# Reordering of the value-transpose, input-unit half, head and intra events in the mLSTM part of the recurrent schedule

A Trainium2 kernel in raw Bass, reviewed for correctness before it was run.

## The reference

~~~python
import jax
import jax.numpy as jnp
from jax import lax
import numpy as np
D_MODEL = 1024
BATCH = 1
SEQ = 256
DEPTH = 2
DEC_BATCH = 1
DEC_SEQ = 64
PAST_LEN = 256
CHUNK = 64
D_PLE = 256
N_ATT = (DEPTH + 1) // 2
N_REC = DEPTH // 2
HEAD_DIM = 64
FOX_HEADS = 8
Q_BLOCK = 128
SWA_HEADS = 8
SWA_KV_HEADS = 2
SWA_GROUP = SWA_HEADS // SWA_KV_HEADS
WINDOW = 128
WINDOW_CHUNKS = WINDOW // CHUNK
ML_HEADS = 4
ML_QK = 128
ML_V = 256
D_FF = 4096
CONV_W = 3
EPS = 1e-6
NEG = -1e30
ATT_SIZES = (FOX_HEADS * HEAD_DIM, FOX_HEADS * HEAD_DIM, FOX_HEADS * HEAD_DIM, FOX_HEADS, SWA_HEADS * HEAD_DIM, SWA_KV_HEADS * HEAD_DIM, SWA_KV_HEADS * HEAD_DIM)
REC_SIZES = (ML_HEADS * ML_QK, ML_HEADS * ML_QK, ML_HEADS * ML_V, ML_HEADS, ML_HEADS, ML_HEADS * ML_V)
ATT_IN = 3 * FOX_HEADS * HEAD_DIM + FOX_HEADS + SWA_HEADS * HEAD_DIM + 2 * SWA_KV_HEADS * HEAD_DIM
REC_IN = 2 * ML_HEADS * ML_QK + 2 * ML_HEADS * ML_V + 2 * ML_HEADS
ATT_OUT = (FOX_HEADS + SWA_HEADS) * HEAD_DIM
REC_OUT = ML_HEADS * ML_V
kernel_name = 'hybrid_fox_swa_mlstm_stream_step'
def rmsnorm(x, g):
    xf = x.astype(jnp.float32)
    y = xf * lax.rsqrt(jnp.mean(xf * xf, axis=-1, keepdims=True) + EPS)
    return (y * g.astype(jnp.float32)).astype(x.dtype)
def split_cols(z, sizes):
    idx, acc = [], 0
    for s in sizes[:-1]:
        acc += s
        idx.append(acc)
    return jnp.split(z, idx, axis=-1)
def fox_block(q, k, v, fq, fk, qpos, kpos):
    s = jnp.einsum('bqhd,bkhd->bhqk', q, k, preferred_element_type=jnp.float32) * (HEAD_DIM ** -0.5)
    s = s + (jnp.transpose(fq, (0, 2, 1))[..., :, None] - jnp.transpose(fk, (0, 2, 1))[..., None, :])
    s = jnp.where(kpos[None, :] <= qpos[:, None], s, NEG)
    w = jax.nn.softmax(s, axis=-1)
    return jnp.einsum('bhqk,bkhd->bqhd', w.astype(v.dtype), v)
def fox_prompt(q, k, v, logf):
    b, S, h, d = q.shape
    nb = S // Q_BLOCK
    F = jnp.cumsum(logf, axis=1)
    pos = jnp.arange(S)
    qb = jnp.swapaxes(q.reshape(b, nb, Q_BLOCK, h, d), 0, 1)
    fb = jnp.swapaxes(F.reshape(b, nb, Q_BLOCK, h), 0, 1)
    pb = pos.reshape(nb, Q_BLOCK)
    o = lax.map(lambda a: fox_block(a[0], k, v, a[1], F, a[2], pos), (qb, fb, pb))
    return jnp.swapaxes(o, 0, 1).reshape(b, S, h, d)
def fox_sample(q, k, v, logf, ck, cv, clogf):
    P, S = ck.shape[1], q.shape[1]
    k_all = jnp.concatenate([ck.astype(k.dtype), k], axis=1)
    v_all = jnp.concatenate([cv.astype(v.dtype), v], axis=1)
    F = jnp.cumsum(jnp.concatenate([clogf.astype(jnp.float32), logf], axis=1), axis=1)
    return fox_block(q, k_all, v_all, F[:, P:], F, P + jnp.arange(S), jnp.arange(P + S))
def sink_attend(q, k, v, sink, valid):
    s = jnp.einsum('bnqhgd,bnkhd->bnhgqk', q, k, preferred_element_type=jnp.float32) * (HEAD_DIM ** -0.5)
    s = jnp.where(valid[None, :, None, None, None, :], s, NEG)
    sk = sink.astype(jnp.float32)[None, None, :, :, None, None]
    m = jnp.maximum(jnp.max(s, axis=-1, keepdims=True), sk)
    e = jnp.exp(s - m)
    w = e / (jnp.sum(e, axis=-1, keepdims=True) + jnp.exp(sk - m))
    return jnp.einsum('bnhgqk,bnkhd->bnqhgd', w.astype(v.dtype), v)
def swa_prompt(q, k, v, sink):
    b, S = q.shape[:2]
    nc = S // CHUNK
    qc = q.reshape(b, nc, CHUNK, SWA_KV_HEADS, SWA_GROUP, HEAD_DIM)
    def band(a):
        ac = a.reshape(b, nc, CHUNK, SWA_KV_HEADS, HEAD_DIM)
        ap = jnp.pad(ac, ((0, 0), (WINDOW_CHUNKS, 0), (0, 0), (0, 0), (0, 0)))
        return jnp.concatenate([ap[:, j:j + nc] for j in range(WINDOW_CHUNKS + 1)], axis=2)
    key_chunk = jnp.arange(nc)[:, None] - WINDOW_CHUNKS + (jnp.arange((WINDOW_CHUNKS + 1) * CHUNK) // CHUNK)[None, :]
    o = sink_attend(qc, band(k), band(v), sink, key_chunk >= 0)
    return o.reshape(b, S, SWA_HEADS * HEAD_DIM)
def swa_sample(q, k, v, sink, ck, cv):
    b, S = q.shape[:2]
    rows = ck.shape[1]
    k_all = jnp.concatenate([ck.astype(k.dtype), k], axis=1)
    v_all = jnp.concatenate([cv.astype(v.dtype), v], axis=1)
    valid = jnp.ones((1, k_all.shape[1]), dtype=bool)
    o = sink_attend(q[:, None], k_all[:, None], v_all[:, None], sink, valid)
    return o.reshape(b, S, SWA_HEADS * HEAD_DIM), k_all[:, -rows:], v_all[:, -rows:]
def att_mixer(h, w_in, fox_fb, swa_sink, w_out, fox_cache, swa_cache):
    b, S, _ = h.shape
    qa, ka, va, fa, qb, kb, vb = split_cols(h @ w_in, ATT_SIZES)
    qa = qa.reshape(b, S, FOX_HEADS, HEAD_DIM)
    ka = ka.reshape(b, S, FOX_HEADS, HEAD_DIM)
    va = va.reshape(b, S, FOX_HEADS, HEAD_DIM)
    logf = jax.nn.log_sigmoid(fa.astype(jnp.float32) + fox_fb.astype(jnp.float32))
    qb = qb.reshape(b, S, SWA_KV_HEADS, SWA_GROUP, HEAD_DIM)
    kb = kb.reshape(b, S, SWA_KV_HEADS, HEAD_DIM)
    vb = vb.reshape(b, S, SWA_KV_HEADS, HEAD_DIM)
    sink = swa_sink.reshape(SWA_KV_HEADS, SWA_GROUP)
    if fox_cache is None:
        oa = fox_prompt(qa, ka, va, logf)
        ob = swa_prompt(qb, kb, vb, sink)
        rows = min(WINDOW, S)
        swa_state = (kb[:, S - rows:], vb[:, S - rows:])
    else:
        oa = fox_sample(qa, ka, va, logf, fox_cache[0], fox_cache[1], fox_cache[2])
        ob, sk, sv = swa_sample(qb, kb, vb, sink, swa_cache[0], swa_cache[1])
        swa_state = (sk, sv)
    out = jnp.concatenate([oa.reshape(b, S, FOX_HEADS * HEAD_DIM), ob], axis=-1) @ w_out
    return out, (ka, va, logf.astype(h.dtype)), swa_state
def mlstm_chunk(state, inp):
    C, n, m = state
    q, k, v, ig, lf = inp
    L = q.shape[1]
    bt = jnp.transpose(jnp.cumsum(lf, axis=1), (0, 2, 1))
    it = jnp.transpose(ig, (0, 2, 1))
    causal = jnp.tril(jnp.ones((L, L), dtype=bool))
    log_d = jnp.where(causal, bt[..., :, None] - bt[..., None, :] + it[..., None, :], NEG)
    log_s = bt + m[..., None]
    m_t = jnp.maximum(log_s, jnp.max(log_d, axis=-1))
    d = jnp.exp(log_d - m_t[..., None])
    s_dec = jnp.exp(log_s - m_t)
    w = jnp.einsum('blhk,bshk->bhls', q, k) * d
    num = jnp.einsum('bhls,bshv->blhv', w, v) + jnp.einsum('bhl,blhk,bhkv->blhv', s_dec, q, C)
    den = jnp.sum(w, axis=-1) + s_dec * jnp.einsum('blhk,bhk->bhl', q, n)
    den = jnp.maximum(jnp.abs(den), jnp.exp(-m_t))
    hh = num / jnp.transpose(den, (0, 2, 1))[..., None]
    m_new = m_t[..., -1]
    g = jnp.exp(bt[..., -1:] - bt + it - m_new[..., None])
    sc = jnp.exp(bt[..., -1] + m - m_new)
    C_new = sc[..., None, None] * C + jnp.einsum('bhs,bshk,bshv->bhkv', g, k, v)
    n_new = sc[..., None] * n + jnp.einsum('bhs,bshk->bhk', g, k)
    return (C_new, n_new, m_new), hh
def mlstm_mixer(h, w_in, ig_b, fg_b, norm_g, w_out, state):
    b, S, _ = h.shape
    f32 = jnp.float32
    q, k, v, ig, fg, og = split_cols(h @ w_in, REC_SIZES)
    q = q.reshape(b, S, ML_HEADS, ML_QK).astype(f32)
    k = k.reshape(b, S, ML_HEADS, ML_QK).astype(f32) * (ML_QK ** -0.5)
    v = v.reshape(b, S, ML_HEADS, ML_V).astype(f32)
    ig = ig.astype(f32) + ig_b.astype(f32)
    lf = jax.nn.log_sigmoid(fg.astype(f32) + fg_b.astype(f32))
    if state is None:
        nc = S // CHUNK
        def to_chunks(a):
            return jnp.swapaxes(a.reshape((b, nc, CHUNK) + a.shape[2:]), 0, 1)
        init = (jnp.zeros((b, ML_HEADS, ML_QK, ML_V), f32), jnp.zeros((b, ML_HEADS, ML_QK), f32), jnp.zeros((b, ML_HEADS), f32))
        new_state, hs = lax.scan(mlstm_chunk, init, (to_chunks(q), to_chunks(k), to_chunks(v), to_chunks(ig), to_chunks(lf)))
        hh = jnp.swapaxes(hs, 0, 1).reshape(b, S, ML_HEADS, ML_V)
    else:
        st = (state[0].astype(f32), state[1].astype(f32), state[2].astype(f32))
        new_state, hh = mlstm_chunk(st, (q, k, v, ig, lf))
    hh = rmsnorm(hh, norm_g.reshape(ML_HEADS, ML_V)).reshape(b, S, REC_OUT)
    out = (jax.nn.sigmoid(og.astype(f32)) * hh).astype(h.dtype) @ w_out
    return out, (new_state[0].astype(h.dtype), new_state[1].astype(h.dtype), new_state[2].astype(h.dtype))
def conv_ffn(h, w_up, conv_w, conv_b, w_down, conv_state):
    b, S, _ = h.shape
    g, u = jnp.split(h @ w_up, 2, axis=-1)
    hist = jnp.zeros((b, CONV_W - 1, D_FF), g.dtype) if conv_state is None else conv_state.astype(g.dtype)
    gp = jnp.concatenate([hist, g], axis=1)
    gc = conv_b
    for j in range(CONV_W):
        gc = gc + gp[:, j:j + S] * conv_w[j]
    y = (jax.nn.gelu(gc) * u) @ w_down
    return y, gp[:, S:]
def trunk(x, pe, prm, fox_cache, swa_cache, ml_state, conv_state):
    fox_new, swa_new, ml_new, conv_new = [], [], [], []
    for i in range(DEPTH):
        h = rmsnorm(x, prm['ln_mix_pre'][i])
        if i % 2 == 0:
            a = i // 2
            fc = None if fox_cache is None else (fox_cache[0][a], fox_cache[1][a], fox_cache[2][a])
            sc = None if swa_cache is None else (swa_cache[0][a], swa_cache[1][a])
            mix, fs, ss = att_mixer(h, prm['w_att_in'][a], prm['fox_fb'][a], prm['swa_sink'][a], prm['w_att_out'][a], fc, sc)
            fox_new.append(fs)
            swa_new.append(ss)
        else:
            r = i // 2
            st = None if ml_state is None else (ml_state[0][r], ml_state[1][r], ml_state[2][r])
            mix, ms = mlstm_mixer(h, prm['w_rec_in'][r], prm['rec_ig_b'][r], prm['rec_fg_b'][r], prm['rec_norm'][r], prm['w_rec_out'][r], st)
            ml_new.append(ms)
        x = x + rmsnorm(mix, prm['ln_mix_post'][i])
        cst = None if conv_state is None else conv_state[i]
        f, cs = conv_ffn(rmsnorm(x, prm['ln_ffn_pre'][i]), prm['w_ffn_up'][i], prm['ffn_conv_w'][i], prm['ffn_conv_b'][i], prm['w_ffn_down'][i], cst)
        conv_new.append(cs)
        x = x + rmsnorm(f, prm['ln_ffn_post'][i])
        x = x + jax.nn.sigmoid(x @ prm['w_ple_gate'][i]) * (pe[i] @ prm['w_ple'][i])
    def stack(states):
        return tuple(jnp.stack(list(parts)) for parts in zip(*states))
    return x, stack(fox_new), stack(swa_new), stack(ml_new), jnp.stack(conv_new)
def setup_inputs(seed: int = 0) -> dict:
    key = jax.random.key(seed)
    ks = iter(jax.random.split(key, 40))
    def nrm(shape, scale):
        return scale * jax.random.normal(next(ks), shape, jnp.float32)
    swa_rows = min(WINDOW, PAST_LEN)
    return {
        'x_prompt': nrm((BATCH, SEQ, D_MODEL), 1.0),
        'x_sample': nrm((DEC_BATCH, DEC_SEQ, D_MODEL), 1.0),
        'p_prompt': nrm((DEPTH, BATCH, SEQ, D_PLE), 1.0),
        'p_sample': nrm((DEPTH, DEC_BATCH, DEC_SEQ, D_PLE), 1.0),
        'cache_fox_k': nrm((N_ATT, DEC_BATCH, PAST_LEN, FOX_HEADS, HEAD_DIM), 1.0),
        'cache_fox_v': nrm((N_ATT, DEC_BATCH, PAST_LEN, FOX_HEADS, HEAD_DIM), 1.0),
        'cache_fox_logf': jax.nn.log_sigmoid(3.0 + nrm((N_ATT, DEC_BATCH, PAST_LEN, FOX_HEADS), 0.5)),
        'cache_swa_k': nrm((N_ATT, DEC_BATCH, swa_rows, SWA_KV_HEADS, HEAD_DIM), 1.0),
        'cache_swa_v': nrm((N_ATT, DEC_BATCH, swa_rows, SWA_KV_HEADS, HEAD_DIM), 1.0),
        'state_mlstm_c': nrm((N_REC, DEC_BATCH, ML_HEADS, ML_QK, ML_V), 0.1),
        'state_mlstm_n': nrm((N_REC, DEC_BATCH, ML_HEADS, ML_QK), 0.5),
        'state_mlstm_m': nrm((N_REC, DEC_BATCH, ML_HEADS), 1.0),
        'state_ffn_conv': nrm((DEPTH, DEC_BATCH, CONV_W - 1, D_FF), 1.0),
        'ln_mix_pre': 1.0 + nrm((DEPTH, D_MODEL), 0.02),
        'ln_mix_post': 1.0 + nrm((DEPTH, D_MODEL), 0.02),
        'ln_ffn_pre': 1.0 + nrm((DEPTH, D_MODEL), 0.02),
        'ln_ffn_post': 1.0 + nrm((DEPTH, D_MODEL), 0.02),
        'w_att_in': nrm((N_ATT, D_MODEL, ATT_IN), D_MODEL ** -0.5),
        'fox_fb': 2.0 + nrm((N_ATT, FOX_HEADS), 0.5),
        'swa_sink': nrm((N_ATT, SWA_HEADS), 0.5),
        'w_att_out': nrm((N_ATT, ATT_OUT, D_MODEL), ATT_OUT ** -0.5),
        'w_rec_in': nrm((N_REC, D_MODEL, REC_IN), D_MODEL ** -0.5),
        'rec_ig_b': nrm((N_REC, ML_HEADS), 0.1),
        'rec_fg_b': 3.0 + nrm((N_REC, ML_HEADS), 0.5),
        'rec_norm': 1.0 + nrm((N_REC, REC_OUT), 0.02),
        'w_rec_out': nrm((N_REC, REC_OUT, D_MODEL), REC_OUT ** -0.5),
        'w_ffn_up': nrm((DEPTH, D_MODEL, 2 * D_FF), D_MODEL ** -0.5),
        'ffn_conv_w': nrm((DEPTH, CONV_W, D_FF), CONV_W ** -0.5),
        'ffn_conv_b': nrm((DEPTH, D_FF), 0.02),
        'w_ffn_down': nrm((DEPTH, D_FF, D_MODEL), D_FF ** -0.5),
        'w_ple': nrm((DEPTH, D_PLE, D_MODEL), D_PLE ** -0.5),
        'w_ple_gate': nrm((DEPTH, D_MODEL, D_MODEL), D_MODEL ** -0.5),
    }
def reference(x_prompt, x_sample, p_prompt, p_sample, cache_fox_k, cache_fox_v, cache_fox_logf, cache_swa_k, cache_swa_v, state_mlstm_c, state_mlstm_n, state_mlstm_m, state_ffn_conv, ln_mix_pre, ln_mix_post, ln_ffn_pre, ln_ffn_post, w_att_in, fox_fb, swa_sink, w_att_out, w_rec_in, rec_ig_b, rec_fg_b, rec_norm, w_rec_out, w_ffn_up, ffn_conv_w, ffn_conv_b, w_ffn_down, w_ple, w_ple_gate):
    prm = {
        'ln_mix_pre': ln_mix_pre, 'ln_mix_post': ln_mix_post, 'ln_ffn_pre': ln_ffn_pre, 'ln_ffn_post': ln_ffn_post,
        'w_att_in': w_att_in, 'fox_fb': fox_fb, 'swa_sink': swa_sink, 'w_att_out': w_att_out,
        'w_rec_in': w_rec_in, 'rec_ig_b': rec_ig_b, 'rec_fg_b': rec_fg_b, 'rec_norm': rec_norm, 'w_rec_out': w_rec_out,
        'w_ffn_up': w_ffn_up, 'ffn_conv_w': ffn_conv_w, 'ffn_conv_b': ffn_conv_b, 'w_ffn_down': w_ffn_down,
        'w_ple': w_ple, 'w_ple_gate': w_ple_gate,
    }
    y_prompt, p_fox, p_swa, p_ml, p_conv = trunk(x_prompt, p_prompt, prm, None, None, None, None)
    y_sample, s_fox, s_swa, s_ml, s_conv = trunk(
        x_sample, p_sample, prm,
        (cache_fox_k, cache_fox_v, cache_fox_logf),
        (cache_swa_k, cache_swa_v),
        (state_mlstm_c, state_mlstm_n, state_mlstm_m),
        state_ffn_conv)
    return (y_prompt, y_sample,
            p_fox[0], p_fox[1], p_fox[2], p_swa[0], p_swa[1], p_ml[0], p_ml[1], p_ml[2], p_conv,
            s_fox[0], s_fox[1], s_fox[2], s_swa[0], s_swa[1], s_ml[0], s_ml[1], s_ml[2], s_conv)
_drawn_inputs = setup_inputs
def setup_inputs(seed=0):
    import zlib
    import numpy as np
    out = dict(_drawn_inputs(seed))
    spreads = {}
    factors = {'cache_fox_logf': 3.061, 'ln_ffn_post': 2.853, 'swa_sink': 8.0, 'rec_norm': 5.449}
    for name, (base, spread) in spreads.items():
        noise = np.random.default_rng([zlib.crc32(name.encode()), seed]).standard_normal(out[name].shape)
        drawn = base * np.exp(spread * noise) if base else spread * noise
        out[name] = jnp.asarray(drawn.astype(out[name].dtype))
    for name, factor in factors.items():
        out[name] = (out[name] * factor).astype(out[name].dtype)
    return out
~~~

## The kernel before

This version passed the check below.

Parts that the change does not touch are left out, as marked.

~~~python
from contextlib import ExitStack
import concourse.bass as bass
from concourse import mybir
ACT = mybir.ActivationFunctionType
ALU = mybir.AluOpType
F32 = mybir.dt.float32
F32R = mybir.dt.float32r
X = mybir.AxisListType.X
P = 128
D = 1024
KT = D // P
TP, TS = 256, 64
T = TP + TS
CH = 64
FF = 4096
FT = FF // P
PAST = 256
HD = 64
NH = 8
MH, DK, DV = 4, 128, 256
EPS = 1e-6
NEG = -1e30
R = 4
TOK = [(0, 128), (128, 128), (256, 64)]
ATT_COLS = [P * j for j in range(12)] + [1544 + P * j for j in range(6)]
REC_COLS = ([P * j for j in range(8)] + [2056 + P * j for j in range(6)] + [1024 + P * j for j in range(8)]
            + [2056 + P * j for j in (6, 7)])
CHUNKS = [0, 4, 1, 2, 3]
ROWS = [2, 0, 1]
UNITS, at = {}, 0
for l, n_in in ((0, len(ATT_COLS)), (1, len(REC_COLS))):
    for name, n in ((f"in{l}", n_in), (f"out{l}", 8), (f"up{l}", 2 * FT), (f"down{l}", FT), (f"ple{l}", 2), (f"gate{l}", 8)):
        UNITS[name] = at
        at += n
N_UNITS = at
AHEAD = 3
def attention_tasks():
    return [(fox, h, t) for fox in (True, False) for h in range(NH) for t in range(3)]
TASKS = attention_tasks()
SKEW_T, SKEW_V = 3, 5
HALF_AT = [0, 2, 4, 6, 8, 10, 12, 14, 16, 18, 19, 20]
TOK_AT = [1, 2, 3, 21, 24, 25]
OUT_FROM = len(TASKS) - 1
def attention_events():
    out = []
    for i in range(len(TASKS) + SKEW_V):
        if i < len(TASKS):
            out.append(("scores", i))
        if i > SKEW_V and (i - SKEW_V) % 6 == 0:
            out.append(("o_read", (i - SKEW_V) // 6 - 1))
        for n, at in enumerate(HALF_AT):
            if at == i:
                out.append(("half", 12 + n // 2, n % 2))
        if 0 <= i - SKEW_T < len(TASKS):
            out.append(("turn", i - SKEW_T))
        if 0 <= i - SKEW_V:
            out.append(("values", i - SKEW_V))
        for n, at in enumerate(TOK_AT):
            if at == i:
                out.append(("tok", 3 + n))
        if 0 <= i - OUT_FROM < 6:
            out.append(("out", i - OUT_FROM))
    return out
def recurrent_events():
    def halves(i):
        return [("half", i, 0), ("half", i, 1)]
    a, b = halves(5), halves(6)
    out = [("unit", 0), ("stats",), ("unit", 1), ("narrow",), ("unit", 2), ("unit", 3), ("unit", 4), ("gates",),
           a[0], ("sums",), a[1], ("arow",), b[0], ("spread", 0), ("spread", 1), b[1], ("spread", 2), ("unit", 7), ("maxima",), ("unit", 8), ("ktok", 0)]
    out += [("weights",), ("unit", 9), ("ktok", 1), ("unit", 10), ("ktok", 2), ("qk", 0), ("unit", 11), ("wT", 0), ("qk", 1), ("unit", 12), ("wT", 1),
            ("qk", 2), ("unit", 13), ("wT", 2), ("unit", 14), ("unit", 15)]
    out += [("vtok", 0, t) for t in range(3)]
    for h in range(MH):
        a, b = halves(16 + 2 * h), halves(17 + 2 * h)
        out += [a[0], ("add", h, 0), ("inter", h, 0), ("add", h, 1), ("inter", h, 1)]
        out += ([("norm", h - 1)] if h else []) + [("add", h, 2), ("inter", h, 2), ("intra", h, 0), a[1]]
        out += ([("heads", h - 1)] if h else []) + [("add", h, 3), ("inter", h, 3), ("intra", h, 1), b[0], ("add", h, 4), b[1], ("inter", h, 4)]
        out += [("vtok", h + 1, t) for t in range(3) if h + 1 < MH] + [("intra", h, 2)]
    return out + [("norm", MH - 1)] + [("out", k) for k in range(6)] + [("heads", MH - 1)]
TURNS_AT = {4: [("par", 2), ("par", 3)], 5: [("pe", 0), ("pe", 1)], 6: [("narrow0", 0)], 7: [("pe", 2), ("pe", 3)],
            8: [("cache", 0), ("cache", 1)], 9: [("cache", 2), ("cache", 3), ("cache", 4)]}
def group_order():
    o = [("x", j) for j in range(4)] + [("par", 1)] + [("x", j) for j in range(4, KT)] + [("par", 0)] + [("in0", i) for i in range(4)]
    for i in range(4, 12):
        o += TURNS_AT.get(i, []) + [("in0", i)]
    o += [("tok", t) for t in range(3)]
    for e in attention_events():
        if e[0] == "half" and e[2] == 0:
            o.append(("in0", e[1]))
        elif e[0] == "values" and e[1] % 6 == 0:
            o.append(("o", e[1] // 6))
        elif e[0] == "tok":
            o.append(e)
        elif e == ("out", 0):
            o += [("out0", 0), ("out0", 1)]
    for l in range(2):
        if l:
            for e in recurrent_events():
                if e[0] == "unit" or (e[0] == "half" and e[2] == 0):
                    o.append(("in1", e[1]))
                elif e[0] == "narrow":
                    o.append(("narrow1", 0))
                elif e[0] == "ktok":
                    o.append(("ktok", e[1]))
                elif e[0] in ("vtok", "intra"):
                    o.append((e[0], 3 * e[1] + e[2]))
                elif e[0] == "heads":
                    o += [("heads", 2 * e[1]), ("heads", 2 * e[1] + 1)]
                elif e == ("out", 0):
                    o += [("out1", 0), ("out1", 1)]
        o += [(f"out{l}", i) for i in range(2, 8)] + [(f"up{l}", i) for i in range(2 * FT)]
        o += [(f"down{l}", 0), (f"cs{l}", 0)] + [(f"down{l}", i) for i in range(1, 8)] + [(f"ple{l}", i) for i in range(8)]
        o += [(f"gate{l}", i) for i in range(8 if l == 0 else 7)]
    return o + [("y", 0), ("y", 1), ("y", 2), ("gate1", 7), ("y", 3), ("y", 4), ("y", 5)]
GROUPS = {key: n for n, key in enumerate(group_order())}
assert len(GROUPS) == len(group_order())
NORMS = {f"{stage}{l}": 4 * l + i for l in range(2) for i, stage in enumerate(("mixpre", "mixpost", "ffnpre", "ffnpost"))}
POOL_TILES = [2, 4, 6]
VECTOR_TILES = [j for j in range(KT) if j not in POOL_TILES]
def eights(stage, j):
    return 8 * (NORMS[stage] // 2) + j + 1
def encoder_step(nc, I, O):
    ctx = ExitStack()
    with ctx:
        def sb(name, shape, dt=F32):
            return ctx.enter_context(nc.sbuf_tensor(name, shape, dt))
        made = {}
        def sem(name):
            if name not in made:
                made[name] = ctx.enter_context(nc.semaphore(name))
            return made[name]
        ARENA = 2 * FT * T * 4
        arena = sb("arena", [P, ARENA // 4])
        nc_at = nc.alloc_sbuf_tensor_at
        base = nc.sbuf_base - ARENA
        FH = nc_at("hidden_hi", [P, FT, T], F32R, offset=base)
        FL = nc_at("hidden_lo", [P, FT, T], F32R, offset=base + FT * T * 4)
        scr0 = base + 8 * T * 4
        scr1 = base + FT * T * 4 + 24 * T * 4
        OH, OL = FH[:, 0:8, :], FL[:, 24:32, :]
        cursor = [scr0]
        def scratch(name, shape, dt=F32):
            n = 4
            for s in shape[1:]:
                n *= s
            a = cursor[0]
            cursor[0] += (n + 31) // 32 * 32
            assert cursor[0] <= scr1, (name, cursor[0] - scr1)
            return nc_at(name, shape, dt, offset=a)
        xtok = scratch("xtok", [P, 3, D])
        petok = scratch("petok", [P, 2, 3, 256])
        prow = scratch("prow", [P, 2, P])
        nrow = scratch("nrow", [P, 2, P])
        pef = scratch("pef", [P, 4, T])
        wnr = scratch("wnr", [P, 2, KT, 8])
        kcache = scratch("kcache", [P, 2, 512])
        startup_end = cursor[0]
        cursor[0] = scr0
        Frow = scratch("Frow", [NH, TP + PAST + TS])
        lfz = scratch("lfz", [NH, 3, T])
        kcT = scratch("kcT", [P, 4, PAST])
        kcdup = scratch("kcdup", [P, 2, P])
        assert cursor[0] <= scr0 + 3 * D * 4
        Ktok = scratch("Ktok", [P, 3, 512])
        Vtok = scratch("Vtok", [P, 3, 512])
        Stok = scratch("Stok", [P, 3, 256])
        PT = scratch("PT", [P, 4, 384])
        cursor[0] = max(cursor[0], startup_end)
        kT = scratch("kT", [P, 4, T])
        kdup = scratch("kdup", [P, 2, T])
        kplain = scratch("kplain", [P, T])
        MFox = scratch("MFox", [P, 384])
        MSwa = scratch("MSwa", [P, 256])
        vcache = scratch("vcache", [P, 2, 512])
        kcs = scratch("kcs", [P, P])
        vcs = scratch("vcs", [P, P])
        clf = scratch("clf", [P, 2, NH])
        sinkb = scratch("sinkb", [P, NH])
        FrowR = scratch("FrowR", [104, TP + PAST + TS], F32R)
        selR = scratch("selR", [104, NH], F32R)
        S_sb = scratch("S_sb", [P, 6, T + 2])
        lftok = scratch("lftok", [P, 3, NH])
        Ftok = scratch("Ftok", [P, 3, NH])
        amax = scratch("amax", [P, 6, 1])
        aden = scratch("aden", [P, 6, 1])
        ainv = scratch("ainv", [P, 6, 1])
        cursor[0] = scr0
        sig = scratch("sig", [P, 8, T])
        Vaug = scratch("Vaug", [P, 2, 3, DV + 1])
        KmT = scratch("Ktok1", [P, 3, 512])
        Dm = scratch("Dm", [P, 3, MH, P])
        wT = scratch("wT", [P, 3, 512])
        C = scratch("C", [P, 2, MH, DV + 1])
        mz = scratch("mz", [8, 4, T])
        gt = scratch("gates_tok", [P, 3, 16])
        ml = {n: scratch("ml_" + n, [P, 3, MH]) for n in
              ("bt", "a", "M", "mp", "muL", "mu", "nmu", "sdec", "em", "g", "t0", "lf")}
        MF = scratch("MF", [P, 3, MH, 2])
        BL = scratch("BL", [P, 2, 12])
        mprev = scratch("mprev", [P, 6, MH])
        muc = scratch("muc", [P, 5, MH])
        scd = scratch("scd", [P, 5, MH])
        aT = scratch("aT", [12, P])
        Y = scratch("Y", [P, 2, 3, DV + 1])
        yf = {n: scratch("y_" + n, [P, 2, 3]) for n in ("den", "r", "ss", "v", "w", "f")}
        Ysq = scratch("Ysq", [P, DV])
        xT = sb("xT", [P, KT, T])
        hH = sb("hH", [P, KT, T], F32R)
        hL = sb("hL", [P, KT, T], F32R)
        mix = sb("mix", [P, KT, T])
        sqb = sb("sqb", [P, KT, T])
        raw = sb("raw", [P, R, D])
        wh = sb("wh", [P, R, D], F32R)
        wl = sb("wl", [P, R, D], F32R)
        gp = sb("gp", [P, 2, T + 4])
        cv = sb("cv", [P, 2, T + 2])
        us = sb("us", [P, 2, T])
        fb = sb("fb", [P, 2, T])
        obuf = fb
        diag = cv[:].rearrange("p s t -> p (s t)")[:, 0:3 * P].rearrange("p (t c) -> p t c", t=3)
        rstd = sb("rstd", [P, T])
        rstd2 = sb("rstd2", [P, T])
        PC = sb("PC", [P, 2, P])
        NC = sb("NC", [P, 2, P])
        cs = sb("cs", [P, 4, FT])
        csT = sb("csT", [P, P])
        peH = sb("peH", [P, 4, T], F32R)
        peL = sb("peL", [P, 4, T], F32R)
        wnH = sb("wnH", [P, 2, KT, 8], F32R)
        wnL = sb("wnL", [P, 2, KT, 8], F32R)
        ident = sb("ident", [P, P])
        ones = sb("ones", [P, P])
        Ut = sb("Ut", [P, P])
        Ub = sb("Ub", [P, P])
        MBlk = sb("MBlk", [P, P])
        cst = sb("cst", [P, 5])
        mark = sb("mark", [1, 1])
        ms = sb("ms", [P, 3])
        rcol = sb("rcol", [P, 3])
        bcol = sb("bcol", [8, 4])
        sgb = us
        bank = [ctx.enter_context(nc.psum_tensor(f"bank{i}", [P, 512], F32)) for i in range(8)]
        raw_landed = [sem(f"raw_landed{i}") for i in range(R)]
        hi_ready, lo_ready, unit_used = sem("hi_ready"), sem("lo_ready"), sem("unit_used")
        bank_done = [sem(f"bank_done{i}") for i in range(4)]
        def gid(name, i=0):
            return GROUPS[name, i]
        def gbank(g):
            return bank[g % 4]
        READ = {}
        def read_by(name, signal, n, first=1):
            for i in range(n):
                READ[gid(name, i)] = (signal, first + i)
        for n, i in enumerate((1, 0, 2, 3)):
            READ[gid("par", i)] = ("par_in", n + 1)
        for name, signal, n in (("x", "x_in", 8), ("pe", "pe_f", 4), ("cache", "cache_read", 5), ("in0", "in_read0", 18),
                                ("narrow0", "narrow_step0", 1), ("tok", "tok_read", 9), ("o", "o_lo0", 8), ("in1", "in_read1", 24),
                                ("narrow1", "narrow_step1", 1), ("ktok", "ktok_read", 3), ("vtok", "vtok_read", 12), ("intra", "Y", 12),
                                ("heads", "mo_f", 8)):
            read_by(name, signal, n)
        for i in range(6):
            READ[gid("y", i)] = ("ytok", i + 1)
        for l in range(2):
            for name, signal, n in (("cs", "csT", 1), ("ple", "ple_sb", 8), ("gate", "sigm", 8)):
                read_by(f"{name}{l}", f"{signal}{l}", n)
            read_by(f"out{l}", f"mix_{l}", 8)
            read_by(f"down{l}", f"mixf_{l}", 8)
            for i in range(2 * FT):
                READ[gid(f"up{l}", i)] = (("us" if i % 2 else "gp") + str(l), i // 2 + 1)
        FULL, uses = {}, [0] * 4
        for l in range(2):
            for i in range(len(ATT_COLS) if l == 0 else len(REC_COLS)):
                FULL[gid(f"in{l}", i)] = (unit_used, UNITS[f"in{l}"] + i + 1)
            for i in range(8):
                FULL[gid(f"out{l}", i)] = (unit_used, UNITS[f"out{l}"] + i + 1)
                FULL[gid(f"down{l}", i)] = (unit_used, UNITS[f"down{l}"] + 4 * i + 4)
                FULL[gid(f"gate{l}", i)] = (unit_used, UNITS[f"gate{l}"] + i + 1)
            for i in range(2 * FT):
# ... lines 279 to 306 left out
        def add_squares(eng, ops, stage):
            for j in range(1, KT - 1):
                k = (KT - 2) * NORMS[stage] + j
                eng.wait_ge(sem("sq"), 8 * NORMS[stage] + j + 1)
                if j > 1:
                    eng.wait_ge(sem("sq_added"), k - 1)
                ops.tensor_tensor(sqb[:, 0, :], sqb[:, 0, :], sqb[:, j, :], ALU.add).then_inc(sem("sq_added"), 1)
        def score_width(i):
            fox, h, t = TASKS[i]
# ... lines 316 to 369 left out
        def _(pool):
# ... lines 371 to 426 left out
            def post_pool(stage):
                inverse_rms(stage)
                pool.wait_ge(sem("rms_copied"), NORMS[stage] // 2 + 1)
                for i, j in enumerate(POOL_TILES):
                    k = len(POOL_TILES) * (NORMS[stage] // 2) + i + 1
                    g.tensor_tensor(mix[:, j, :], mix[:, j, :], rstd2[:], ALU.mult).then_inc(sem("post_pool"), 1)
                    pool.wait_ge(sem("post_pool"), k)
                    g.tensor_tensor(xT[:, j, :], xT[:, j, :], mix[:, j, :], ALU.add).then_inc(sem("x_pool"), 1)
            inverse_rms("mixpre0")
            for l in range(2):
# ... lines 437 to 454 left out
                else:
# ... lines 456 to 460 left out
                    pool.dma_start(C[:, 1, :, DV:DV + 1], I["state_mlstm_n"][0, 0].rearrange("h (k a) -> k h a", a=1),
                                   allow_slow_non_contiguous=True).then_inc(sem("ld_state"), 16)
                    pool.dma_start(mprev[:, 4, :], I["state_mlstm_m"][0].to_broadcast([P, MH])).then_inc(sem("ld_state"), 16)
                    g.memset(gt[:], 0.0)
                    g.memset(mprev[:, 0, :], 0.0)
# ... lines 466 to 471 left out
                    for t in range(3):
                        n = TOK[t][1]
                        for h in range(MH):
                            k = KmT[0:n, t, h * P:(h + 1) * P]
                            g.tensor_scalar(k, k, ml["g"][0:n, t, h:h + 1], None, ALU.mult).then_inc(sem("Kg"), 1)
                    for h in range(MH):
                        pool.wait_ge(sem("Yvar"), h + 1)
                        g.tensor_tensor(yf["w"][:, h % 2, :], yf["v"][:, h % 2, :], cst[:, 2:5], ALU.pow).then_inc(sem("Yroot"), 1)
# ... lines 480 to 507 left out
        def _(pe):
# ... lines 509 to 597 left out
            def input_attention():
# ... lines 599 to 632 left out
                for e in attention_events():
                    if e[0] == "scores":
                        scores(e[1])
                    elif e[0] == "half":
                        in_unit(0, e[1], ks=range(4 * e[2], 4 * e[2] + 4))
                    elif e[0] == "tok":
                        turn_tok(e[1])
                    elif e[0] == "turn":
# ... lines 641 to 650 left out
            def sum_forget():
                pe.wait_ge(sem("const2"), 1)
                pe.wait_ge(sem("lf_tok"), 1)
                L = [lftok[:, 0, :], lftok[:, 1, :], lftok[0:64, 2, :]]
# ... lines 655 to 668 left out
            def turn_tok(i):
                kind, t = i // 3, i % 3
                t0, n = TOK[t]
                gi = gid("tok", i)
                bank_free(pe, gi)
                pe.wait_ge(sem("in_read0"), 12 if kind < 2 else 18)
# ... lines 675 to 702 left out
            def blocks(i):
                fox, h, t = TASKS[i]
                c = h * 64 if fox else (h // 4) * 64
                V = Vtok if fox else Stok[:, :, P:2 * P]
# ... lines 707 to 738 left out
            def input_recurrent():
                for e in recurrent_events():
# ... lines 741 to 767 left out
                    elif name == "spread":
                        t = a[0]
                        pe.wait_ge(sem("maT_read"), 1)
                        for h in range(MH):
                            r = 4 * t + h
                            m = mmul(bank[5 + t][:, h * P:(h + 1) * P], ident[0:12, r:r + 1].to_broadcast([12, P]), aT[:], start=True, stop=True)
# ... lines 774 to 782 left out
                    elif name == "qk":
# ... lines 784 to 786 left out
                        if t:
                            pe.wait_ge(sem("mw"), t)
                        for h in range(MH):
                            m = mmul(bank[4][0:n, h * P:h * P + n], mix[:, h, t0:t0 + n], mix[:, 4 + h, t0:t0 + n], start=True, stop=True)
                        m.then_inc(sem("mqk"), 1)
                    elif name == "wT":
# ... lines 793 to 795 left out
                        if t:
                            pe.wait_ge(sem("mwT_read"), t)
                        for h in range(MH):
                            m = trans(bank[5][0:n, h * P:h * P + n], Dm[0:n, t, h, 0:n], ident[0:n, 0:n])
                        m.then_inc(sem("mwT"), 1)
                    elif name == "vtok":
                        h, t = a
                        t0, n = TOK[t]
                        gi = gid("vtok", 3 * h + t)
                        bank_free(pe, gi)
                        pe.wait_ge(sem("in_read1"), 16 + 2 * h)
                        for v in range(2):
                            m = trans(gbank(gi)[0:n, v * P:(v + 1) * P], sqb[:, 2 * h + v, t0:t0 + n], ident[:])
                        m.then_inc(bank_done[gi % 4], 1)
                    elif name == "add":
                        h, i = a
                        k, c = 5 * h + i, CHUNKS[i]
# ... lines 813 to 820 left out
                        mmul(bank[(7, 5)[k % 2]][:, 0:DV + 1], KmT[r0:r0 + 64, t, h * P:(h + 1) * P], Vaug[r0:r0 + 64, h % 2, t, :],
                             start=True, stop=True).then_inc(sem("C_add"), 1)
                    elif name == "inter":
                        h, i = a
                        k, c = 5 * h + i, CHUNKS[i]
# ... lines 826 to 834 left out
                        mmul(bank[(6, 4)[k % 2]][r0:r0 + 64, 0:DV + 1], mix[:, h, t0:t0 + 64], C[:, c // 4, h, :], start=True, stop=True)\
                            .then_inc(sem("inter_done"), 1)
                    elif name == "intra":
                        h, t = a[0], ROWS[a[1]]
                        n = TOK[t][1]
                        gi = gid("intra", 3 * h + a[1])
                        bank_free(pe, gi)
                        pe.wait_ge(sem("mwT_read"), 3)
                        mmul(gbank(gi)[0:n, 0:DV + 1], wT[0:n, t, h * P:h * P + n], Vaug[0:n, h % 2, t, :], start=True, stop=True)\
                            .then_inc(bank_done[gi % 4], 1)
                    elif name == "heads":
                        h = a[0]
                        pe.wait_ge(sem("Yn"), 3 * h + 3)
                        for v in range(2):
                            gi = gid("heads", 2 * h + v)
                            bank_free(pe, gi)
                            turn_rows(gi, T, lambda t, n: Y[0:n, h % 2, t, 0:DV], v)
# ... lines 852 to 922 left out
        def _(act):
            A = nc.scalar.activation
# ... lines 925 to 949 left out
            def tok_copy(i):
                kind, t = i // 3, i % 3
                gi = gid("tok", i)
                n = TOK[t][1]
                bank_full(act, gi)
# ... lines 955 to 980 left out
            def input_attention():
# ... lines 982 to 1012 left out
                for e in attention_events():
                    if e[0] == "scores":
                        weights(e[1])
                    elif e[0] == "half":
                        if e[2]:
                            hi(e[1] + R)
                    elif e[0] == "tok":
                        tok_copy(e[1])
                    elif e[0] == "turn":
# ... lines 1022 to 1025 left out
            def input_recurrent():
# ... lines 1027 to 1030 left out
                for e in recurrent_events():
# ... lines 1032 to 1052 left out
                    elif name == "weights":
# ... lines 1054 to 1058 left out
                        for t in range(3):
                            n = TOK[t][1]
                            for h in range(MH):
                                ins = A(Dm[0:n, t, h, 0:n], Dm[0:n, t, h, 0:n], ACT.Exp, bias=ml["nmu"][0:n, t, h:h + 1])
                            ins.then_inc(sem("mD"), 1)
                    elif name == "wT":
                        t = a[0]
                        n = TOK[t][1]
                        act.wait_ge(sem("mwT"), t + 1)
                        src = bank[5][0:n, :].rearrange("p (h c) -> p h c", h=MH)[:, :, 0:n]
                        dst = wT[0:n, t, :].rearrange("p (h c) -> p h c", h=MH)[:, :, 0:n]
                        A(dst, src, ACT.Copy).then_inc(sem("mwT_read"), 1)
                    elif name == "vtok":
                        h, t = a
                        n = TOK[t][1]
                        gi = gid("vtok", 3 * h + t)
                        bank_full(act, gi)
                        if 3 * h + t == 0:
                            act.wait_ge(sem("C_init"), 1)
                        A(Vaug[0:n, h % 2, t, 0:DV], gbank(gi)[0:n, 0:DV], ACT.Copy).then_inc(sem("vtok_read"), 1)
                    elif name == "inter":
                        h, i = a
                        k, c = 5 * h + i, CHUNKS[i]
                        t, r = c // 2, slice(64 * (c % 2), 64 * (c % 2) + 64)
                        act.wait_ge(sem("inter_done"), k + 1)
                        A(Y[r, h % 2, t, :], bank[(6, 4)[k % 2]][r, 0:DV + 1], ACT.Copy, scale=ml["sdec"][r, t, h:h + 1]).then_inc(sem("inter_read"), 1)
                    elif name == "intra":
                        h, t = a[0], ROWS[a[1]]
                        n = TOK[t][1]
# ... lines 1088 to 1091 left out
                        A(Ysq[0:n, :], Y[0:n, h % 2, t, 0:DV], ACT.Square, accum_out=yf["ss"][0:n, h % 2, t:t + 1]).then_inc(sem("Yss"), 1)
                    elif name == "heads":
                        for v in range(2):
                            j = 2 * a[0] + v
# ... lines 1096 to 1184 left out
        def _(dve):
            V = nc.vector
# ... lines 1187 to 1198 left out
            def mean_square(stage):
                dve.wait_ge(sem("sq_sum"), NORMS[stage] + 1)
                V.tensor_scalar(ms[:], bank[4][:, 0:3], 1.0 / D, EPS, ALU.mult, ALU.add).then_inc(sem("ms"), 1)
            def rms_diagonal(stage):
                dve.wait_ge(sem("rcol"), NORMS[stage] + 1)
# ... lines 1204 to 1209 left out
            def postnorm(stage, low, between):
# ... lines 1211 to 1216 left out
                for i, j in enumerate(VECTOR_TILES):
                    V.tensor_tensor(mix[:, j, :], mix[:, j, :], bank[5][:, 0:T], ALU.mult).then_inc(sem("post_vector"), 1)
                    dve.wait_ge(sem("post_vector"), k0 + i + 1)
                    V.tensor_tensor(xT[:, j, :], xT[:, j, :], mix[:, j, :], ALU.add).then_inc(sem("x_vector"), 1)
                    if i + 1 in between:
                        lo(between[i + 1])
# ... lines 1223 to 1236 left out
            def narrow(l, z):
# ... lines 1238 to 1241 left out
                if l == 0:
                    dve.wait_ge(sem("ld_bias"), 48)
                V.tensor_scalar(z[:, 0, :], z[:, 0, :], bcol[:, l:l + 1], None, ALU.add).then_inc(s, 1)
                dve.wait_ge(s, 2)
                k = 1 if l == 0 else 2
# ... lines 1247 to 1266 left out
            def scores_moved(i):
# ... lines 1268 to 1273 left out
                if fox:
                    m = MFox[0:n, 384 - w:384] if t < 2 else MFox[0:n, 0:w]
                    V.scalar_tensor_tensor(out=S_sb[0:n, b, 0:w], in0=src[0:n, 0:w], scalar=Ftok[0:n, t, h:h + 1], in1=m,
                                           op0=ALU.add, op1=ALU.add).then_inc(sem("s_moved"), 1)
                else:
                    V.tensor_copy(S_sb[0:n, b, w - 1:w], sinkb[0:n, h:h + 1])
                    if t < 2:
                        V.tensor_tensor(S_sb[0:n, b, 0:w - 1], src[0:n, 0:w - 1], MSwa[0:n, 256 - (w - 1):256], ALU.add).then_inc(sem("s_moved"), 1)
                    else:
                        V.tensor_copy(S_sb[0:n, b, 0:w - 1], src[0:n, 0:w - 1]).then_inc(sem("s_moved"), 1)
# ... lines 1284 to 1393 left out
            def input_recurrent():
# ... lines 1395 to 1414 left out
                def maxima(t):
                    dve.wait_ge(sem("mspread"), t + 1)
                    b = bank[5 + t][:, :].rearrange("p (h s) -> p h s", h=MH)
                    V.tensor_reduce(MF[:, t, :, :], bank[5 + t][:, :].rearrange("p (h c s) -> p h c s", h=MH, c=2), X, ALU.max)
                    for h in range(MH):
                        ins = V.tensor_tensor(Dm[:, t, h, :], b[:, h, :], MBlk[:], ALU.add)
                    link(ins)
                    V.tensor_reduce(ml["M"][:, t, :], Dm[:, t], X, ALU.max).then_inc(sem("mD_raw"), 1)
                def running_maxima():
                    dve.wait_ge(sem("mD_raw"), 3)
                    dve.wait_ge(sem("ld_state"), 48)
                    for c in range(5):
                        t, half = c // 2, c % 2
                        link(V.tensor_tensor(muc[:, c, :], mprev[:, c, :], MF[:, t, :, half], ALU.max))
                        if c < 4:
                            dst = mprev[:, c + 1, :] if c < 3 else mprev[:, 5, :]
                            link(V.tensor_tensor(dst, muc[:, c, :], BL[:, half, 4 * t:4 * t + 4], ALU.add))
                        else:
                            link(V.tensor_tensor(mz[:, 3, 0:4], muc[0:8, c, :], BL[0:8, half, 4 * t:4 * t + 4], ALU.add))
                    for t in range(3):
                        for half in range(2):
# ... lines 1436 to 1442 left out
                    V.tensor_tensor(fl["sdec"], fl["mp"], fl["mu"], ALU.subtract)
                    link(V.tensor_tensor(fl["t0"], fl["bt"], fl["mu"], ALU.add))
                    V.tensor_scalar(fl["em"], fl["t0"], -1.0, None, ALU.mult)
                    V.tensor_tensor(fl["g"], fl["a"], fl["muL"], ALU.subtract)
                    V.tensor_tensor(scd[:], mprev[:, 0:5, :], muc[:], ALU.subtract).then_inc(sem("mexp_in"), 1)
                def head_norm(h):
# ... lines 1449 to 1456 left out
                    link(V.tensor_tensor(v, v, yf["ss"][:, b, :], ALU.mult))
                    V.tensor_scalar(v, v, 1.0 / DV, EPS, ALU.mult, ALU.add).then_inc(sem("Yvar"), 1)
                def head_scale(h):
                    b = h % 2
# ... lines 1461 to 1466 left out
                for e in recurrent_events():
# ... lines 1468 to 1508 left out
                    elif name == "maxima":
                        running_maxima()
                    elif name == "norm":
                        head_scale(a[0])
                    elif name == "qk":
# ... lines 1514 to 1516 left out
                        dve.wait_ge(sem("mqk"), t + 1)
                        src = bank[4][0:n, :].rearrange("p (h c) -> p h c", h=MH)[:, :, 0:n]
                        V.tensor_tensor(Dm[0:n, t, :, 0:n], src, Dm[0:n, t, :, 0:n], ALU.mult).then_inc(sem("mw"), 1)
                    elif name == "inter":
                        h, i = a
                        k, c = 5 * h + i, CHUNKS[i]
# ... lines 1523 to 1525 left out
                        V.scalar_tensor_tensor(out=C[:, s, h, :], in0=C[:, s, h, :], scalar=scd[:, c, h:h + 1],
                                               in1=bank[(7, 5)[k % 2]][:, 0:DV + 1], op0=ALU.mult, op1=ALU.add).then_inc(sem("C_new"), 1)
                    elif name == "intra":
                        h, t = a[0], ROWS[a[1]]
                        n = TOK[t][1]
                        gi = gid("intra", 3 * h + a[1])
                        bank_full(dve, gi)
                        dve.wait_ge(sem("inter_read"), 5 * h + (2, 3, 5)[a[1]])
                        V.tensor_tensor(Y[0:n, h % 2, t, :], gbank(gi)[0:n, 0:DV + 1], Y[0:n, h % 2, t, :], ALU.add).then_inc(sem("Y"), 1)
                        if a[1] == 2:
                            dve.wait_ge(sem("Y"), 3 * h + 3)
                            head_norm(h)
                    elif name == "heads":
                        h = a[0]
                        dve.wait_ge(sem("og"), 8 if h == MH - 1 else 6)
                        for v in range(2):
                            j = 2 * h + v
                            gi = gid("heads", j)
                            bank_full(dve, gi)
                            V.scalar_tensor_tensor(out=obuf[:, v, :], in0=gbank(gi)[:, 0:T], scalar=NC[:, 1, 96 + j:97 + j],
# ... lines 1546 to 1550 left out
            for l in range(2):
# ... lines 1552 to 1566 left out
                def ffn_round(it, first=False):
                    for s in range(2):
# ... lines 1569 to 1580 left out
                        for tap in (1, 0):
                            V.scalar_tensor_tensor(out=cv[:, s, :], in0=gp[:, s, tap:tap + T + 2], scalar=PC[:, l, bass.ds(j + 32 * tap, 1)],
                                                   in1=cv[:, s, :], op0=ALU.mult, op1=ALU.add).then_inc(sem(f"conv{l}"), 1)
                            if tap:
                                dve.wait_ge(sem(f"conv{l}"), it * 4 + (2 * s + 1))
# ... lines 1586 to 1607 left out
                for i in range(8):
# ... lines 1609 to 1611 left out
                    dve.wait_ge(sem(f"sg{l}"), i + 1)
                    V.tensor_tensor(xT[:, i, :], xT[:, i, :], sgb[:, i % 2, :], ALU.add).then_inc(sem(f"x_out{l}"), 1)
                    lo(UNITS[f"gate{l}"] + i + R)
                    if l == 0 and i:
# ... lines 1616 to 1620 left out
_OUTS = [
    ("y_prompt", (1, TP, D)), ("y_sample", (1, TS, D)),
    ("p_fox_k", (1, 1, TP, NH, HD)), ("p_fox_v", (1, 1, TP, NH, HD)), ("p_fox_logf", (1, 1, TP, NH)),
    ("p_swa_k", (1, 1, P, 2, HD)), ("p_swa_v", (1, 1, P, 2, HD)),
    ("p_ml_c", (1, 1, MH, DK, DV)), ("p_ml_n", (1, 1, MH, DK)), ("p_ml_m", (1, 1, MH)), ("p_conv", (2, 1, 2, FF)),
    ("s_fox_k", (1, 1, TS, NH, HD)), ("s_fox_v", (1, 1, TS, NH, HD)), ("s_fox_logf", (1, 1, TS, NH)),
    ("s_swa_k", (1, 1, P, 2, HD)), ("s_swa_v", (1, 1, P, 2, HD)),
    ("s_ml_c", (1, 1, MH, DK, DV)), ("s_ml_n", (1, 1, MH, DK)), ("s_ml_m", (1, 1, MH)), ("s_conv", (2, 1, 2, FF)),
]
_SQUEEZED = {"p_fox_k", "p_fox_v", "p_fox_logf"}
def kernel(**inputs):
# ... lines 1632 to 1636 left out
    for name, a in inputs.items():
        a = np.ascontiguousarray(a)
        arrays[f"in_{name}"] = a
        ins[name] = nc.dram_tensor(f"in_{name}", a.shape, F32, kind="ExternalInput").ap()
    outs = {n: nc.dram_tensor(f"out_{n}", s, F32, kind="ExternalOutput").ap() for n, s in _OUTS}
# ... lines 1642 to 1645 left out
~~~

## The change

The change moves the three value-transpose turns (`vtok`) of heads 1 to 3 to the start of that head's own events, where they used to be issued at the tail of the previous head. For head 0 the first half of the next input unit goes out ahead of the transposes, so TensorE has work while the last value units are read out. `heads` of the previous head moves ahead of the second half-unit, which then fills time before the next state update. The group numbering and the TensorE, ScalarE and VectorE loops derive from the same event list, so all of them follow the new order.

~~~diff
--- before.py
+++ after.py
@@ -68,15 +68,14 @@
     out = [("unit", 0), ("stats",), ("unit", 1), ("narrow",), ("unit", 2), ("unit", 3), ("unit", 4), ("gates",),
            a[0], ("sums",), a[1], ("arow",), b[0], ("spread", 0), ("spread", 1), b[1], ("spread", 2), ("unit", 7), ("maxima",), ("unit", 8), ("ktok", 0)]
     out += [("weights",), ("unit", 9), ("ktok", 1), ("unit", 10), ("ktok", 2), ("qk", 0), ("unit", 11), ("wT", 0), ("qk", 1), ("unit", 12), ("wT", 1),
             ("qk", 2), ("unit", 13), ("wT", 2), ("unit", 14), ("unit", 15)]
-    out += [("vtok", 0, t) for t in range(3)]
     for h in range(MH):
         a, b = halves(16 + 2 * h), halves(17 + 2 * h)
-        out += [a[0], ("add", h, 0), ("inter", h, 0), ("add", h, 1), ("inter", h, 1)]
-        out += ([("norm", h - 1)] if h else []) + [("add", h, 2), ("inter", h, 2), ("intra", h, 0), a[1]]
-        out += ([("heads", h - 1)] if h else []) + [("add", h, 3), ("inter", h, 3), ("intra", h, 1), b[0], ("add", h, 4), b[1], ("inter", h, 4)]
-        out += [("vtok", h + 1, t) for t in range(3) if h + 1 < MH] + [("intra", h, 2)]
+        tok = [("vtok", h, t) for t in range(3)]
+        out += ([a[0]] + tok if h == 0 else tok + [a[0]]) + [("add", h, 0), ("inter", h, 0), ("add", h, 1), ("inter", h, 1)]
+        out += ([("norm", h - 1)] if h else []) + [("add", h, 2), ("inter", h, 2), ("intra", h, 0)]
+        out += ([("heads", h - 1)] if h else []) + [a[1], ("add", h, 3), ("inter", h, 3), ("intra", h, 1), b[0], ("add", h, 4), b[1], ("inter", h, 4), ("intra", h, 2)]
     return out + [("norm", MH - 1)] + [("out", k) for k in range(6)] + [("heads", MH - 1)]
 TURNS_AT = {4: [("par", 2), ("par", 3)], 5: [("pe", 0), ("pe", 1)], 6: [("narrow0", 0)], 7: [("pe", 2), ("pe", 3)],
             8: [("cache", 0), ("cache", 1)], 9: [("cache", 2), ("cache", 3), ("cache", 4)]}
 def group_order():
~~~

## The check

The check is the build for the chip, then a run in the instruction-level simulator with its race detector on. The run must end, and the outputs must be finite and agree with the reference within bounds. The ways it can end:

A. it passes
B. a data race: two accesses to the same memory (SBUF, PSUM or DRAM) that nothing orders, a PSUM bank conflict among them
C. a semaphore race: a wait that different increments can meet, or an increment or clear that is not ordered with a wait and can change what the wait sees
D. deadlock or hang: instructions wait on each other for ever, whether the build finds the cycle, the simulator stops, or the run times out
E. NaN or inf turns up in an output or on the way
F. wrong values: finite, but they differ from the reference by more than the check allows
G. a read of memory that was never written or still holds another tile's data, or an access out of bounds
H. the build refuses the kernel: no space, an operand or instruction that the hardware rules do not allow, or a check of the builder such as low-precision accumulation
I. the chip stops the program with an error

## The review, before the run

**What the edit moves.** Only `recurrent_events()` changes. The engines shown walking it, and `group_order()`, use the same list, so numbering and issue order stay consistent. What can break is the rotation of the four PSUM banks: `gbank(g)` is `bank[g % 4]`, and a group may take its bank only after group g-4 has been read (`READ`, via `bank_free`). The body of `bank_free` is not shown. The `READ` table and its call sites leave little doubt about what it waits for.

**Head 0, the riskiest place.** The new order is `half 16,0`, `vtok 0,0..2`, `add/inter 0..2`, `intra 0,0`, then `half 16,1`. `group_order()` numbers a half-unit at its first half and skips `norm`, and `add` and `inter`, which use banks 4 to 7. Let ("in1", 16) be G.
- `vtok` 0, 1, 2 are G+1, G+2, G+3.
- `intra` 0 is G+4, which is the same bank as G.

On TensorE, `intra 0,0` calls `bank_free(pe, gi)`. The previous user of that bank is ("in1", 16), with `READ` equal to ("in_read1", 17). Its reader needs `FULL`, which is `unit_used` at `UNITS["in1"] + 17`.

That count comes only when the unit is complete, meaning after `half 16,1` has issued k-tiles 4 to 7. `half 16,1` stands behind `intra 0,0` in TensorE's own in-order stream. So TensorE waits for `in_read1 >= 17` while only 16 units can have been read, and it is the only engine that can produce the seventeenth. The other engines then run dry behind it.

The old order numbered the three `vtok` first, then ("in1", 16) = G, then `intra 0` = G+1. Only one group was opened while the unit was half done.

If `bank_free` did not wait there, `intra` with `start=True` would overwrite unit 16's partial sum. On a chip that would be wrong values.

**Heads 1 to 3.** Here `tok` precedes `a[0]`. With `vtok` at A to A+2:
- the unit is A+3, `intra h,0` is A+4, and `heads` are A+5 and A+6;
- `a[1]` closes the unit, and then `intra h,1` is A+7, the unit's bank, so its wait can be met;
- the second unit is A+8, after `intra h,0` was read; `intra h,2` is A+9, after the first `heads` group.

No cycle appears in these. Three groups open inside the half-done unit, against four for head 0.

**Other items checked.**
- `vtok` waits `in_read1 >= 16 + 2 * h`. Value units 14+2h and 15+2h are issued earlier in every head, so this can be met.
- `Vaug[:, h % 2]`: its refill for head h follows `add` and `intra` of head h-2 in TensorE order, and ScalarE copies only after `bank_full`. This is safe.
- `heads` waits `Yn >= 3h + 3`. `norm` for that head still precedes it, and its inputs come from the previous head's `intra`. This is safe.
- `Y[:, h % 2]` keeps its `inter_read` waits of 5h + (2, 3, 5). All five `inter` events still precede `intra h,2`.
- Weight staging: `hi(e[1] + R)` runs four units ahead and on second halves, so units 16 and 17 are staged earlier.
- Numerics, shapes, dtypes and initialisation are untouched.

**Least trust:** the h == 0 branch `[a[0]] + tok` followed by `("intra", h, 0)` ahead of `a[1]`.

Chances: A 3%, B 1%, C 0.5%, D 93%, E 0.5%, F 1%, G 0.5%, H 0.5%, I 0%.

Forecast: D.

## The result

The version deadlocked.

~~~text
DeadlockException: Deadlock detected!
simulate(): machine quiescent with 11 timeline(s) still parked — deadlock:
  core 0 I-323: parked on SemWait { wait: SyncWait { sync_type: semaphore, id: 105, ant_name: Some("lo_ready"), wait_mode: sem_ge_imm, wait_value: Some(153), wait_reg: None }, receive_overhead_ns: 0 }
  core 0 I-4257: parked on SemWait { wait: SyncWait { sync_type: semaphore, id: 184, ant_name: Some("in_read1"), wait_mode: sem_ge_imm, wait_value: Some(17), wait_reg: None }, receive_overhead_ns: 12 }
  core 0 I-7224: parked on DeviceAcquire { device: Engine { engine: Activation, component: WAIT_STAGE }, role: OTHER, parts: DeviceParts { mask: 65535, mode: 0 } }
  core 0 I-7224: parked on SemWait { wait: SyncWait { sync_type: semaphore, id: 202, ant_name: Some("Y"), wait_mode: sem_ge_imm, wait_value: Some(1), wait_reg: None }, receive_overhead_ns: 8 }
  core 0 I-7226: parked on DeviceAcquire { device: Engine { engine: Activation, component: WAIT_STAGE }, role: OTHER, parts: DeviceParts { mask: 65535, mode: 0 } }
  core 0 I-759: parked on SemWait { wait: SyncWait { sync_type: semaphore, id: 145, ant_name: Some("Yvar"), wait_mode: sem_ge_imm, wait_value: Some(1), wait_reg: None }, receive_overhead_ns: 35 }
  core 0 I-761: parked on DeviceAcquire { device: Engine { engine: Pool, component: WAIT_STAGE }, role: OTHER, parts: DeviceParts { mask: 65535, mode: 0 } }
  core 0 I-763: parked on DeviceAcquire { device: Engine { engine: Pool, component: WAIT_STAGE }, role: OTHER, parts: DeviceParts { mask: 65535, mode: 0 } }
  core 0 I-765: parked on DeviceAcquire { device: Engine { engine: Pool, component: WAIT_STAGE }, role: OTHER, parts: DeviceParts { mask: 65535, mode: 0 } }
  core 0 I-767: parked on DeviceAcquire { device: Engine { engine: Pool, component: WAIT_STAGE }, role: OTHER, parts: DeviceParts { mask: 65535, mode: 0 } }
  core 0 I-8932: parked on SemWait { wait: SyncWait { sync_type: semaphore, id: 109, ant_name: Some("bank_done2"), wait_mode: sem_ge_imm, wait_value: Some(14), wait_reg: None }, receive_overhead_ns: 11 }
  Core 0: DVE waits for PE, PE waits for DVE.
  The program has branches, so an instruction said to be still to come may never run.
  Core 0: DVE is stuck at I-8932 (EventSemaphore, just before kernel.py:1533): bank_done2 (Sem109) is 13 and must be >= 14. PE I-4258 (Matmult, kernel.py:842) would add 1, but comes 1 instruction after I-4257, where PE is stuck; 9 more instructions would add to it.
[cut]
~~~

## The repair

A later version passed the same check. Against the failing version:

~~~diff
--- before.py
+++ after.py
@@ -65,20 +65,19 @@
     def halves(i):
         return [("half", i, 0), ("half", i, 1)]
     a, b = halves(5), halves(6)
     out = [("unit", 0), ("stats",), ("unit", 1), ("narrow",), ("unit", 2), ("unit", 3), ("unit", 4), ("gates",),
            a[0], ("sums",), a[1], ("arow",), b[0], ("spread", 0), ("spread", 1), b[1], ("spread", 2), ("unit", 7), ("maxima",), ("unit", 8), ("ktok", 0)]
     out += [("weights",), ("unit", 9), ("ktok", 1), ("unit", 10), ("ktok", 2), ("qk", 0), ("unit", 11), ("wT", 0), ("qk", 1), ("unit", 12), ("wT", 1),
             ("qk", 2), ("unit", 13), ("wT", 2), ("unit", 14), ("unit", 15)]
     for h in range(MH):
         a, b = halves(16 + 2 * h), halves(17 + 2 * h)
-        tok = [("vtok", h, t) for t in range(3)]
-        out += ([a[0]] + tok if h == 0 else tok + [a[0]]) + [("add", h, 0), ("inter", h, 0), ("add", h, 1), ("inter", h, 1)]
+        out += [("vtok", h, t) for t in range(3)] + [a[0], ("add", h, 0), ("inter", h, 0), ("add", h, 1), ("inter", h, 1)]
         out += ([("norm", h - 1)] if h else []) + [("add", h, 2), ("inter", h, 2), ("intra", h, 0)]
         out += ([("heads", h - 1)] if h else []) + [a[1], ("add", h, 3), ("inter", h, 3), ("intra", h, 1), b[0], ("add", h, 4), b[1], ("inter", h, 4), ("intra", h, 2)]
     return out + [("norm", MH - 1)] + [("out", k) for k in range(6)] + [("heads", MH - 1)]
 TURNS_AT = {4: [("par", 2), ("par", 3)], 5: [("pe", 0), ("pe", 1)], 6: [("narrow0", 0)], 7: [("pe", 2), ("pe", 3)],
             8: [("cache", 0), ("cache", 1)], 9: [("cache", 2), ("cache", 3), ("cache", 4)]}
 def group_order():
     o = [("x", j) for j in range(4)] + [("par", 1)] + [("x", j) for j in range(4, KT)] + [("par", 0)] + [("in0", i) for i in range(4)]
     for i in range(4, 12):
         o += TURNS_AT.get(i, []) + [("in0", i)]
~~~

## Why

The fault is the head-0 branch `[a[0]] + tok if h == 0` in `recurrent_events()`, together with `("intra", h, 0)` standing ahead of `a[1]`. The same list numbers the PSUM groups and drives the engine loops. A group's bank is `bank[g % 4]`, so a group must wait until group g-4 has been read.

`group_order()` can be counted.
- Attention, up to and including `("out0", 1)`, takes groups 0 to 58. The rest of layer 0 takes 59 to 153.
- Layer 1 then spends 20 groups before the halves of unit 16: units 0 to 15, `narrow1` and three `ktok`.
- So ("in1", 16) is group 174, on bank 2.
- In the failing version the three `vtok` are 175, 176 and 177, and `intra` 0,0 is 178, on bank 2 again.

On TensorE, in code order:
1. `half 16,0` opens group 174.
2. The three `vtok` and some `add` and `inter` events follow.
3. `intra` 0,0 waits for bank 2. By `READ` that means `in_read1` at 17.
4. `half 16,1`, which completes unit 16, comes after that wait.

`FULL` for ("in1", 16) is `unit_used` at 132 + 16 + 1 = 149. That count needs the second half, so group 174 cannot be declared full.

On VectorE, `intra` 0,0 also precedes `half 16,1` in the event list. VectorE is parked there, on `bank_done2`.

The waits therefore close. TensorE is parked at I-4257 on `in_read1` at 17, one instruction before the `intra` matmul I-4258 (kernel.py:842). VectorE needs that matmul for `bank_done2` at 14. The tool puts it as "DVE waits for PE, PE waits for DVE." So the read of unit 16 is VectorE's to make. It cannot make it, because it is stuck and because the unit is unfinished.

Two other printed waits are followers. `Y` at 1 is raised by VectorE's `intra` step, and `Yvar` at 1 is raised by `head_norm`, after the third of those steps.

The repair issues `vtok` h,0 to h,2 and then `a[0]` for every head, 0 included. For head 0 the `vtok` become 174 to 176, unit 16 becomes 177, and `intra` 0,0 stays 178. Its predecessor on bank 2 is now `vtok` 0,0, which TensorE issued complete and ScalarE reads earlier. The next group on unit 16's bank is 181, `intra` 0,2, which follows `a[1]` in the list. The wait can now be met, so this cures the cycle and does not merely silence the check.

Dropping the name `tok` is only inlining. For heads 1 to 3 the failing and repaired orders are identical, and the repaired version passed, so that part of the change was not at fault. `intra` h,0 stood ahead of `a[1]` before the change too, and moving `heads` ahead of `a[1]` survives the repair. For head 0 that place of `intra` 0,0 became harmful once `a[0]` stood ahead of the three `vtok`. Placing `a[1]` ahead of `intra` 0,0 for head 0 would also break this cycle (not run).

Some points are not settled. The body of `bank_free` and VectorE's code for `half` events are left out. Their roles are inferred from `READ`, `FULL` and the tool's message. The wait on `lo_ready` at 153 is probably weight staging held up behind the same stall, but the instruction that owns it is not shown.

## On a chip

The program would hang on a chip as well. The semaphore waits themselves cannot be met in each engine's instruction order, and the Trainium skill's page "Debugging Trainium Hangs" lists an unsatisfiable set of semaphore waits as a cause of kernel hangs. This rests on that page and the code; no chip run is shown.

## The review in hindsight

The review named the fault, the place and the letter. The deciding step was numbering the groups around head 0: `vtok` at G+1 to G+3, and "`intra` 0 is G+4, which is the same bank as G". It then checked that `half 16,1` stands behind that wait in TensorE's own stream. The predicted wait, `in_read1` at 17, is the one the tool printed for TensorE. The separate count for heads 1 to 3 was also right, since the repaired version keeps that order and passed.

Two details were loose. "The other engines then run dry behind it" understates VectorE. The tool shows VectorE inside the cycle, waiting on `bank_done2` for the `intra` matmul while owing the read that TensorE waits for. Walking VectorE's copy of the event list would have shown it at `intra` 0,0, before `half 16,1`.

The weight-staging line cited `hi(e[1] + R)`, which is printed only in ScalarE's attention loop. The recurrent counterpart is left out above, so that item was not really closed. Neither detail affected the forecast.

## What to carry to other kernels

When a schedule rotates N accumulator banks by group number, list every group opened between the first and last piece of a split accumulation. If N or more later groups are opened before the last piece, one of them reuses the unfinished bank. Where that reuse waits for the bank's read and the same in-order engine issues the last piece, the engine blocks on its own later work; where it does not wait, the partial sum is at risk. After any reordering, redo this count for the first and last trips separately, because a special case for one trip can break a rotation that the other trips satisfy.
